# A change to a kernel

A Trainium2 kernel in Tile. Each change is traced through the code before it is run; then its result is given, and at the end why.

## The inputs

From the reference program:

~~~python
D_MODEL = 2048
BATCH = 1
SEQ = 512
DEPTH = 1
EXPAND = 2
D_MIX = EXPAND * D_MODEL
N_GROUPS = 4
GROUP = D_MIX // N_GROUPS
RWKV_HEAD = 64
RWKV_HEADS = GROUP // RWKV_HEAD
RWKV_LORA_W = 64
RWKV_LORA_A = 64
RWKV_GN_EPS = 64e-5
FOX_HEAD = 64
FOX_HEADS = GROUP // FOX_HEAD
GDN_HEAD = 128
GDN_HEADS = GROUP // GDN_HEAD
GDN_CONV = 4
GDN_CHUNK = 64
DIFF_HEAD = 64
DIFF_HEADS = GROUP // (2 * DIFF_HEAD)
Q_BLOCK = 128
NORM_EPS = 1e-6
N_RWKV = 3 * GROUP + RWKV_LORA_W + RWKV_LORA_A
N_FOX = 3 * GROUP + FOX_HEADS
N_GDN = 3 * GROUP + 2 * GDN_HEADS
N_DIFF = 3 * GROUP
N_IN = N_RWKV + N_FOX + N_GDN + N_DIFF + D_MIX
kernel_name = 'hybrid_rwkv7_fox_gdn_diff_block'
_first_inputs = setup_inputs
_narrow_inputs = setup_inputs
~~~

The reference program's inputs, by name, type and shape:

~~~text
x: float32 [1, 512, 2048]
norm_g: float32 [1, 2048]
w_in: float32 [1, 2048, 16544]
w_out: float32 [1, 4096, 2048]
rwkv_mu: float32 [1, 3200]
rwkv_w0: float32 [1, 1024]
rwkv_w_up: float32 [1, 64, 1024]
rwkv_a0: float32 [1, 1024]
rwkv_a_up: float32 [1, 64, 1024]
rwkv_k_k: float32 [1, 1024]
rwkv_k_a: float32 [1, 1024]
rwkv_r_k: float32 [1, 16, 64]
rwkv_ln_g: float32 [1, 1024]
rwkv_ln_b: float32 [1, 1024]
fox_q_g: float32 [1, 64]
fox_k_g: float32 [1, 64]
fox_f_b: float32 [1, 16]
gdn_conv: float32 [1, 4, 3072]
gdn_a_log: float32 [1, 8]
gdn_dt_bias: float32 [1, 8]
gdn_norm_g: float32 [1, 128]
diff_q_g: float32 [1, 64]
diff_k_g: float32 [1, 64]
diff_lq1: float32 [1, 64]
diff_lk1: float32 [1, 64]
diff_lq2: float32 [1, 64]
diff_lk2: float32 [1, 64]
diff_subln_g: float32 [1, 128]
~~~

## The kernel

This version passes the check below. Parts that the changes do not touch are left out, as marked.

~~~python
import heapq
import math
from contextlib import ExitStack
import concourse.bass as bass
import concourse.tile as tile
from concourse import mybir
from concourse._compat import with_exitstack
from concourse.masks import make_identity
F32 = mybir.dt.float32
F32R = mybir.dt.float32r
BF16 = mybir.dt.bfloat16
I32 = mybir.dt.int32
AF = mybir.ActivationFunctionType
ALU = mybir.AluOpType
AX = mybir.AxisListType
PSUM = bass.MemoryType.PSUM
DRAM = bass.MemoryType.DRAM
P = 128
T = 512
NT = T // P
D = 2048
KT = D // P
G = 1024
NJ = G // P
C = 64
NCH = T // C
MT = 4 * NJ
# ... lines 28 to 33 left out
BIG = 1.0e30
SLACK = 1.2
PRIO_CHAIN = 0
PRIO_W = 1_000_000
PRIO_EVAC = 2_000_000
PRIO_MIX = 4_000_000
PRIO_FILL = 6_000_000
PRIO_GEMM = 8_000_000
@with_exitstack
def hybrid_kernel(ctx: ExitStack, tc: tile.TileContext, ins, out, steps=tuple(range(NJ)), ydbg=None, tail=True):
    nc = tc.nc
    TT = nc.vector.tensor_tensor
    TS = nc.vector.tensor_scalar
    STT = nc.vector.scalar_tensor_tensor
    ACT = nc.scalar.activation
    pe = [0.0]
    def MM(o, a, b, **kw):
        n, m = math.prod(b.shape[1:]), math.prod(a.shape[1:])
        if a.dtype == F32:
            pe[0] += 4 * max(n, m, 32) / 2400
        else:
            pe[0] += max(n, 256 if a.dtype == F32R else 128) / 2400
        return nc.tensor.matmul(o, a, b, **kw)
    def transpose(o, a):
        pe[0] += 0.108
        return nc.tensor.transpose(o, a, ident)
    prio = {}
    def band(base):
        for b, (lo, hi) in list(prio.items()):
            if band.cur == b:
                prio[b] = (lo, tc.cur_priority)
        band.cur = base
        tc.cur_priority = prio.setdefault(base, (base, base))[1]
# ... lines 67 to 70 left out
    cp = ctx.enter_context(tc.tile_pool(name="cp", bufs=1))
    wp = ctx.enter_context(tc.tile_pool(name="wp", bufs=1))
    dr = ctx.enter_context(tc.tile_pool(name="dr", bufs=1, space=DRAM))
    pa = ctx.enter_context(tc.tile_pool(name="pa", bufs=1, space=PSUM))
# ... lines 75 to 77 left out
    def bank(tag, name, hold):
        n = len(banks[tag])
        held[name] = tag, taken[tag] % n
        banks[tag][taken[tag] % n] = pe[0] + SLACK * hold
        taken[tag] += 1
        return pa.tile([P, T], F32, name=name, tag=tag, bufs=n)
    def release(name, wait):
        tag, i = held[name]
        banks[tag][i] = pe[0] + SLACK * wait
    def free(tag, n=1):
        while True:
            b = banks[tag]
            t = max(b[(taken[tag] + i) % len(b)] for i in range(n))
            if t <= pe[0]:
                return
            yield min(t - pe[0], 1.0)
# ... lines 94 to 97 left out
    def until(*what):
        while what not in done:
            yield 0.5
    def pacc(name):
        return bank("acc", name, 0.0)
    def psc(name, hold=2.0):
        return bank("sc", name, hold)
    def ptr(name, hold=2.0):
        return bank("tr", name, hold)
    def ppo(name, hold=2.0):
        return bank("po", name, hold)
    hp_cm = tc.tile_pool(name="hp", bufs=1, side="right")
    hp = hp_cm.__enter__()
    xp_cm = tc.tile_pool(name="xp", bufs=1)
    mp = xp_cm.__enter__()
    band(PRIO_W)
    ident = cp.tile([P, P], F32, name="ident")
    make_identity(nc, ident)
    identb = cp.tile([P, P], BF16, name="identb")
    nc.vector.tensor_copy(identb, ident)
    def rsqrt_in(src, y, q, h):
        TS(y.bitcast(I32), src.bitcast(I32), 1, None, op0=ALU.logical_shift_right)
        TS(y.bitcast(I32), y.bitcast(I32), -1.0, float(0x5F3759DF), op0=ALU.mult, op1=ALU.add)
        TS(h, src, -0.5, None, op0=ALU.mult)
        for _ in range(3):
            TT(q, y, y, op=ALU.mult)
            TT(q, q, h, op=ALU.mult)
            STT(y, q, 1.5, y, op0=ALU.add, op1=ALU.mult)
    def rsqrt(pool, src, n, user, j):
        y, q, h = [pool.tile([P, n], F32, name=f"{v}_{user}{j}", tag=f"{v}_{user}", bufs=1)
                   for v in ("rsy", "rsq", "rsh")]
        rsqrt_in(src, y, q, h)
        return y
    w_in_v = w_in.rearrange("(k p) n -> p k n", p=P)
    def load_tm(wr, part, ca, cb):
        wv = wr.rearrange("p (k n) -> p k n", n=256)
        ks = slice(part * 4, part * 4 + 4)
        nc.sync.dma_start(wv[:, :, 0:P], w_in_v[:, ks, ca:ca + P])
        nc.sync.dma_start(wv[:, :, P:256], w_in_v[:, ks, cb:cb + P])
    def mm_tm(accs, t, part, wh, wl, ks=range(4)):
        o = accs[t // 2][:, (t % 2) * 256:(t % 2) * 256 + 256]
        ts_ = slice(t * P, (t + 1) * P)
        for k4 in ks:
            k = part * 4 + k4
            sl = slice(k4 * 256, (k4 + 1) * 256)
            MM(o, hh[:, k, ts_], wh[:, sl], start=(k == 0 and t % 2 == 0), stop=False)
            MM(o, hl[:, k, ts_], wh[:, sl], start=False, stop=False)
            MM(o, hh[:, k, ts_], wl[:, sl], start=False, stop=(k == KT - 1 and t % 2 == 1))
    hh = hp.tile([P, KT, T], F32R, name="hh")
    hl = hp.tile([P, KT, T], F32R, name="hl")
    xs = [mp.tile([P, D], F32, name=f"x{t}") for t in range(NT)]
    gB = mp.tile([P, D], F32, name="gB")
    w0 = []
    def load_x(t):
        nc.sync.dma_start(xs[t], x[t * P:(t + 1) * P, :])
    load_x(0)
    nc.scalar.dma_start(gB, ins["norm_g"].to_broadcast([P, D]))
    load_x(1)
    for part in range(4):
        wr = wp.tile([P, 1024], F32, name=f"w0r{part}", tag="wr", bufs=2) if part < 2 else \
            mp.tile([P, 1024], F32, name=f"w0r{part}")
        load_tm(wr, part, FOX0 + 2 * G, DIFF0 + 2 * G)
        w0.append((wr, mp.tile([P, 1024], F32R, name=f"w0h{part}"), mp.tile([P, 1024], F32R, name=f"w0l{part}")))
# ... lines 161 to 163 left out
    ssx = mp.tile([P, NT], F32, name="ssx")
    for t in range(NT):
        band(PRIO_W)
        sq = mp.tile([P, D], F32, name=f"xsq{t}", tag="xsq", bufs=1)
        ACT(sq, xs[t], AF.Square, accum_out=ssx[:, t:t + 1])
        st = mp.tile([P, 4], F32, name=f"xst{t}", tag="xst", bufs=1)
        TS(st[:, 0:1], ssx[:, t:t + 1], 1.0 / D, 1e-6, op0=ALU.mult, op1=ALU.add)
        rsqrt_in(*[st[:, i:i + 1] for i in range(4)])
        for q in range(4):
            fs = slice(q * T, (q + 1) * T)
            STT(xs[t][:, fs], xs[t][:, fs], st[:, 1:2], gB[:, fs], op0=ALU.mult, op1=ALU.mult)
            ph = bank(("sc", "cr", "sc", "cg")[q], f"ph{t}_{q}", 0.0)
            for i in range(4):
# ... lines 177 to 180 left out
            nc.scalar.copy(dst, phv)
            TT(hl[:, 4 * q:4 * q + 4, t * P:(t + 1) * P], phv, dst.bitcast(F32), op=ALU.subtract)
        for part in range(4):
            wr, wh, wl = w0[part]
            if t == 0:
                band(PRIO_W)
                nc.scalar.copy(wh, wr)
                nc.gpsimd.tensor_tensor(wl, wr, wh.bitcast(F32), op=ALU.subtract)
            band(PRIO_GEMM)
            mm_tm(accs0, t, part, wh, wl)
    band(PRIO_W)
    ones = cp.tile([P, P], F32, name="ones")
    nc.gpsimd.memset(ones, 1.0)
    tri = cp.tile([P, P], F32, name="tri")
    nc.gpsimd.affine_select(out=tri, in_=ones, pattern=[[1, P]], compare_op=ALU.is_ge,
                            fill=0.0, base=0, channel_multiplier=-1)
    sgt = cp.tile([P, P], F32, name="sgt")
    nc.gpsimd.affine_select(out=sgt, in_=ones, pattern=[[-1, P]], compare_op=ALU.is_gt,
                            fill=0.0, base=0, channel_multiplier=1)
    zb = mp.tile([P, P], BF16, name="zb")
    nc.gpsimd.memset(zb, 0.0)
    negm_q = cp.tile([P, P], BF16, name="negm_q")
    nc.gpsimd.affine_select(out=negm_q, in_=zb, pattern=[[-1, P]], compare_op=ALU.is_ge,
                            fill=-BIG, base=0, channel_multiplier=1)
    negm_t = cp.tile([P, P], BF16, name="negm_t")
    nc.gpsimd.affine_select(out=negm_t, in_=zb, pattern=[[1, P]], compare_op=ALU.is_ge,
                            fill=-BIG, base=0, channel_multiplier=-1)
    mask2 = cp.tile([P, P], F32, name="mask2")
# ... lines 209 to 214 left out
    bones = cp.tile([P, P], F32, name="bones")
# ... lines 216 to 218 left out
    scanm = cp.tile([P, T], BF16, name="scanm")
    nc.gpsimd.memset(scanm, 1.0)
    nc.gpsimd.memset(scanm.rearrange("p (c t) -> p c t", t=C)[:, :, 0:1], 0.0)
    al = cp.tile([P, T], F32, name="al")
    disti = mp.tile([P, T], I32, name="disti")
# ... lines 224 to 228 left out
    mp_cm = tc.tile_pool(name="mp", bufs=1)
    mp = mp_cm.__enter__()
    lcp_cm = tc.tile_pool(name="lcp", bufs=1, side="right")
    lcp = lcp_cm.__enter__()
    wcount = [0]
    WN = 1024
    def wsplit(wr, n=WN):
        wh = wp.tile([P, WN], F32R, name=f"wh{wcount[0]}", tag="wh", bufs=3)
        wcount[0] += 1
        wl = wp.tile([P, WN], F32R, name=f"wl{wcount[0]}", tag="wl", bufs=3)
        nc.scalar.copy(wh[:, 0:n], wr[:, 0:n])
        TT(wl[:, 0:n], wr[:, 0:n], wh[:, 0:n].bitcast(F32), op=ALU.subtract)
        return wh, wl
    def wtile():
        return wp.tile([P, WN], F32, name=f"wr{wcount[0]}", tag="wr", bufs=2)
# ... lines 244 to 280 left out
            if part == 3:
                yield need
                band(PRIO_EVAC)
                evac(b, accs[b])
    ydr = [dr.tile([P, T], F32, name=f"ydr{m}") for m in range(MT)]
    def put_y(m, y):
        nc.sync.dma_start(ydr[m], y)
        if ydbg is not None:
            nc.sync.dma_start(ydbg[m], y)
    def mix(acc, i, dst):
        ACT(dst, acc, AF.Copy, scale=omu[:, i:i + 1])
        STT(dst[:, 1:T], acc[:, 0:T - 1], vec("rwkv_mu", i), dst[:, 1:T], op0=ALU.mult, op1=ALU.add)
    stage = wtile()
    rows1, rows2 = stage[:, 0:P], stage[:, P:2 * P]
    lq = stage[:, 2 * P:4 * P].rearrange("p (i f) -> p i f", f=C)
    lprod = stage[:, 4 * P:5 * P].rearrange("p (i f) -> p i f", f=C)
    nc.vector.memset(stage[:, 0:2 * P], 1.0)
    at = {}
    r = 0
    for name, n in (("rwkv_mu", 25), ("rwkv_w0", 8), ("rwkv_a0", 8), ("rwkv_k_k", 8), ("rwkv_k_a", 8),
                    ("rwkv_r_k", 8), ("rwkv_ln_g", 8), ("rwkv_ln_b", 8),
                    ("diff_subln_g", 1), ("gdn_norm_g", 1)):
        src = ins[name][0]
        if name == "rwkv_r_k":
            src = src.rearrange("h d -> (h d)")
        nc.sync.dma_start(rows1[r:r + n, :], src.rearrange("(n p) -> n p", p=P))
        at[name] = r
        r += n
    nc.sync.dma_start(rows2[0:96, :], ins["gdn_conv"][0].rearrange("k (n p) -> (k n) p", p=P))
    gains = ("fox_q_g", "fox_k_g", "diff_q_g", "diff_k_g")
    for i, name in enumerate(gains):
        nc.sync.dma_start(rows2[96 + i:97 + i, :].rearrange("p (h f) -> p h f", f=C),
                          ins[name][0:1, :].unsqueeze(1).to_broadcast([1, 2, C]))
    vec1 = cp.tile([P, P], F32, name="vec1")
    vec2 = cp.tile([P, P], F32, name="vec2")
    omu = cp.tile([P, 25], F32, name="omu")
    w0h = cp.tile([P, 16], F32, name="w0h")
    ka2 = cp.tile([P, 16], F32, name="ka2")
    gain = cp.tile([P, 4], F32, name="gain")
    sub8 = cp.tile([P, 1], F32, name="sub8")
    ls = cp.tile([P, 2], F32, name="ls")
    nlam = cp.tile([P, 1], F32, name="nlam")
    lo = cp.tile([P, T], F32, name="lo")
    fold = cp.tile([C, 32], F32, name="fold")
    beta = cp.tile([P, NT, 8], F32, name="beta")
    gg = cp.tile([P, NT * 8], F32, name="gg")
    gcs = cp.tile([P, NT * 8], F32, name="gcs")
    cdr = dr.tile([16, T], F32, name="cdr")
    gcd = dr.tile([NT, 8, P], F32, name="gcd")
    eg = cp.tile([P, 3, NT, 8], F32, name="eg")
    eg_neg = cp.tile([P, NT, 8], F32, name="eg_neg")
    alog = cp.tile([P, 8], F32, name="alog")
    nc.sync.dma_start(alog, ins["gdn_a_log"].to_broadcast([P, 8]))
    fbias = cp.tile([P, 24], F32, name="fbias")
    nc.sync.dma_start(fbias[:, 0:16], ins["fox_f_b"].to_broadcast([P, 16]))
    nc.sync.dma_start(fbias[:, 16:24], ins["gdn_dt_bias"].to_broadcast([P, 8]))
    for i, name in enumerate(("diff_lq1", "diff_lk1", "diff_lq2", "diff_lk2")):
        nc.sync.dma_start(lq[:, i, :], ins[name].to_broadcast([P, C]))
    def vec(name, i=0):
        return vec1[:, at[name] + i:at[name] + i + 1]
    def convw(tap, n):
        return vec2[:, tap * 24 + n:tap * 24 + n + 1]
    def constants():
        pv = ptr("pv")
        transpose(pv[:, 0:P], rows1)
        transpose(pv[:, P:2 * P], rows2)
        nc.vector.tensor_copy(vec1, pv[:, 0:P])
        nc.vector.tensor_copy(vec2, pv[:, P:2 * P])
        TS(omu, vec1[:, at["rwkv_mu"]:at["rwkv_mu"] + 25], -1.0, 1.0, op0=ALU.mult, op1=ALU.add)
        TS(w0h, vec1[:, at["rwkv_w0"]:at["rwkv_w0"] + 16], 0.5, None, op0=ALU.mult)
        TS(ka2[:, 0:8], vec1[:, at["rwkv_k_a"]:at["rwkv_k_a"] + 8], 0.5, None, op0=ALU.mult)
        TS(ka2[:, 8:16], ka2[:, 0:8], -1.0, 1.0, op0=ALU.mult, op1=ALU.add)
        nc.vector.tensor_copy(gain, vec2[:, 96:100])
        for i in (0, 2):
            TS(gain[:, i:i + 1], gain[:, i:i + 1], C ** -0.5, None, op0=ALU.mult)
        TS(sub8, vec("diff_subln_g"), 0.8, None, op0=ALU.mult)
        TT(lprod, lq[:, 0::2, :], lq[:, 1::2, :], op=ALU.mult)
        nc.vector.tensor_reduce(ls, lprod, axis=AX.X, op=ALU.add)
        ACT(ls, ls, AF.Exp)
        TT(nlam, ls[:, 1:2], ls[:, 0:1], op=ALU.subtract)
        TS(nlam, nlam, -(0.8 - 0.6 * math.exp(0.0)), None, op0=ALU.add)
    def gates_gemm():
        band(PRIO_W)
        wr = wtile()
        wv = wr[:, 0:512].rearrange("p (k n) -> p k n", n=32)
        nc.sync.dma_start(wv[:, :, 0:16], w_in_v[:, :, FOX0 + 3 * G:FOX0 + 3 * G + 16])
        nc.sync.dma_start(wv[:, :, 16:32], w_in_v[:, :, GDN0 + 3 * G:GDN0 + 3 * G + 16])
        whl = wp.tile([P, WN], F32R, name="whl", tag="wh", bufs=3)
        whv = whl.rearrange("p (k s n) -> p k s n", s=2, n=32)
        nc.scalar.copy(whv[:, :, 0, :], wv)
        TT(whv[:, :, 1, :], wv, whv[:, :, 0, :].bitcast(F32), op=ALU.subtract)
        band(PRIO_GEMM)
        acc_g = pacc("acc_gates")
        for k in range(KT):
            band(PRIO_GEMM)
            sl = slice(k * C, (k + 1) * C)
            MM(acc_g[0:C, :], whl[:, sl], hh[:, k, :], start=(k == 0), stop=False)
            MM(acc_g[0:C, :], whl[:, sl], hl[:, k, :], start=False, stop=(k == KT - 1))
            yield
        return acc_g
    def gates(fab0):
        pf = ptr("pf")
        for t in range(NT):
            MM(pf[:, t * 32:(t + 1) * 32], fab0[:, t * P:(t + 1) * P], fold, start=True, stop=True)
        fab = mp.tile([P, NT, 32], F32, name="fab", tag="at", bufs=4)
        pfv = pf[:, 0:128].rearrange("p (t n) -> p t n", n=32)
        TT(fab[:, :, 0:24], pfv[:, :, 0:24], fbias.unsqueeze(1).to_broadcast([P, NT, 24]), op=ALU.add)
        ACT(beta, pfv[:, :, 24:32], AF.Tanh, scale=0.5)
        TS(beta, beta, 0.5, 0.5, op0=ALU.mult, op1=ALU.add)
        fa = fab[:, :, 0:24]
        e1 = mp.tile([P, NT, 24], F32, name="e1", tag="at", bufs=4)
        STT(e1, fa, -1.0, fa, op0=ALU.mult, op1=ALU.min)
        ACT(e1, e1, AF.Exp)
        e2 = mp.tile([P, NT, 24], F32, name="e2", tag="at", bufs=4)
        TS(e2, e1, 2.0, None, op0=ALU.add)
        nc.vector.reciprocal(e2, e2)
        TT(e1, e1, e2, op=ALU.mult)
        s2 = mp.tile([P, NT, 24], F32, name="s2", tag="tmp", bufs=2)
        TT(s2, e1, e1, op=ALU.mult)
        TS(e2, s2, 1.0 / 17, None, op0=ALU.mult)
        for kk in range(7, 0, -1):
            STT(e2, e2, 1.0 / (2 * kk + 1), s2, op0=ALU.add, op1=ALU.mult)
        STT(e2, e2, 1.0, e1, op0=ALU.add, op1=ALU.mult)
        lf = mp.tile([P, NT, 24], F32, name="lf", tag="at", bufs=4)
        TS(lf[:, :, 0:16], fa[:, :, 0:16], 0.0, None, op0=ALU.min)
        STT(lf[:, :, 0:16], e2[:, :, 0:16], -2.0, lf[:, :, 0:16], op0=ALU.mult, op1=ALU.add)
        TS(lf[:, :, 16:24], fa[:, :, 16:24], 0.0, None, op0=ALU.max)
        STT(lf[:, :, 16:24], e2[:, :, 16:24], 2.0, lf[:, :, 16:24], op0=ALU.mult, op1=ALU.add)
        ACT(alog, alog, AF.Exp)
        STT(lf[:, :, 16:24], lf[:, :, 16:24], -1.0, alog.unsqueeze(1).to_broadcast([P, NT, 8]),
            op0=ALU.mult, op1=ALU.mult)
        lf_c = mp.tile([P, NT, 16], F32, name="lf_c", tag="at", bufs=4)
        nc.vector.tensor_copy(lf_c, lf[:, :, 0:16])
        nc.vector.tensor_copy(gg.rearrange("p (t h) -> p t h", h=8), lf[:, :, 16:24])
        yield 7.0
        yield from free("tr")
        pcs = ptr("pcs", 1.0e9)
        for t in range(NT):
            o = pcs[:, t * 16:(t + 1) * 16]
            for s in range(t):
                MM(o, ones, lf_c[:, s, :], start=(s == 0), stop=False)
            MM(o, tri, lf_c[:, t, :], start=(t == 0), stop=True)
        for i, m in enumerate((tri, sgt, ones)):
            MM(pcs[:, 64 + 32 * i:96 + 32 * i], m, gg, start=True, stop=True)
        nc.vector.tensor_copy(gcs, pcs[:, 64:96])
        cf = mp.tile([P, NT, 16], F32, name="cf", tag="at", bufs=4)
        nc.vector.tensor_copy(cf, pcs[:, 0:64].rearrange("p (t h) -> p t h", h=16))
        yield 1.2
        yield from free("sc")
        pct = psc("pct")
        for t in range(NT):
            MM(pct[0:16, t * P:(t + 1) * P], cf[:, t, :], ident, start=True, stop=True)
        MM(pct[32:64, 0:P], gcs, ident, start=True, stop=True)
        gct = mp.tile([C, P], F32, name="gct", tag="at", bufs=4)
        nc.vector.tensor_copy(gct[32:64], pct[32:64, 0:P])
        nc.gpsimd.dma_start(gcd.rearrange("t h s -> (t h) s"), gct[32:64])
        ncf = mp.tile([16, T], F32, name="ncf", tag="at", bufs=4)
        ACT(ncf, pct[0:16, :], AF.Copy, scale=-1.0)
        nc.scalar.dma_start(cdr, ncf)
        ACT(eg, pcs[:, 64:160].rearrange("p (i t h) -> p i t h", i=3, h=8), AF.Exp)
        TS(eg_neg, eg[:, 0], -1.0, None, op0=ALU.mult)
        release("pcs", 2.0)
        done.add(("gates",)); print("AT",round(pe[0]),("gates",))
    c1 = 0.5 * math.exp(-0.5)
    def rwkv_evac(j, i, acc):
        s = "rkv"[i]
        if s == "v":
            t = mp.tile([P, T], F32, name=f"rw_{s}{j}", tag="bon", bufs=2)
        else:
            t = lcp.tile([P, T], F32, name=f"rw_{s}{j}", tag="lc", bufs=8)
        mix(acc, 8 * i + j, t)
        return t
    def rwkv_local(j, res, st):
        rm, km, vm = res["r"], res["k"], res["v"]
        js = slice(j * P, (j + 1) * P)
        lw_up = res["up"]
        yield from until("solved", j - 1)
        yield from free("sc", 2)
        pw = psc(f"pw{j}", 2.5)
        MM(pw, lw_up[0:C, :], lo[0:C, :], start=True, stop=True)
        pw2 = psc(f"pa{j}", 2.5)
        MM(pw2, lw_up[C:P, :], lo[C:P, :], start=True, stop=True)
        lw = lcp.tile([P, T], F32, name=f"lw{j}", tag="lc", bufs=8)
        ACT(lw, pw, AF.Tanh, scale=0.5, bias=w0h[:, j:j + 1])
        ta = lcp.tile([P, T], F32, name=f"ta{j}", tag="lc", bufs=8)
        ACT(ta, pw2, AF.Tanh, scale=0.5, bias=w0h[:, 8 + j:9 + j])
        TS(lw, lw, -c1, -c1, op0=ALU.mult, op1=ALU.add)
        yield 1.2
# ... lines 469 to 472 left out
        E1 = lcp.tile([P, NCH, C + 1], F32, name=f"E1_{j}", tag="lc", bufs=8)
        nc.gpsimd.memset(E1[:, :, 0:1], 1.0)
        ACT(E1[:, :, 1:C + 1], lwv, AF.Exp)
        Wc = mp.tile([P, NCH], F32, name=f"Wc{j}", tag="Wc", bufs=2)
        nc.gpsimd.tensor_copy(Wc, E1[:, :, C])
        E2 = lcp.tile([P, T], F32, name=f"E2_{j}", tag="lc", bufs=8)
        ACT(E2, lw, AF.Exp, scale=-1.0)
        yield 1.2
        kk = lcp.tile([P, T], F32, name=f"kk{j}", tag="lc", bufs=8)
        ACT(kk, km, AF.Copy, scale=vec("rwkv_k_k", j))
        cv = lambda t: t.rearrange("p (c t) -> p c t", t=C)
        BK = mp.tile([P, NCH, 2, C], F32, name=f"BK{j}", tag="BK", bufs=1)
        t1 = lcp.tile([P, T], F32, name=f"t1_{j}", tag="lc", bufs=8)
        STT(t1, ta, 1.0, E2, op0=ALU.add, op1=ALU.mult)
        STT(BK[:, :, 0, :], cv(t1), -0.5, cv(kk), op0=ALU.mult, op1=ALU.mult)
        TS(ta, ta, ka2[:, j:j + 1], ka2[:, 8 + j:9 + j], op0=ALU.mult, op1=ALU.add)
        TT(ta, ta, km, op=ALU.mult)
        ACT(km, km, AF.Square, scale=vec("rwkv_k_k", j))
        TT(BK[:, :, 1, :], cv(ta), cv(E2), op=ALU.mult)
        STT(ta, rm, vec("rwkv_r_k", j), ta, op0=ALU.mult, op1=ALU.mult)
        yield 5.0
        yield from free("tr")
# ... lines 495 to 497 left out
        nr = mp.tile([P, NT, 2], F32, name=f"nr{j}", tag="nr", bufs=1)
        TS(nr, pn[:, 0:8].rearrange("p (t h) -> p t h", h=2), 1e-6, None, op0=ALU.add)
        nc.vector.reciprocal(nr, nr)
        NV = mp.tile([P, NCH, 2], F32, name=f"NV{j}", tag="NV", bufs=2)
# ... lines 502 to 506 left out
        blk = dr.tile([NB, 32, 32], F32, name=f"blk{j}", tag="blk", bufs=2)
        st.update(AR=AR, ET=ET, BKt=BKt, ZV=ZV, W=Wc, bon=vm, blk=blk)
        for q in range(2):
            yield from until("rwkv_half", j - 1, q)
            qs = slice(4 * q, 4 * q + 4)
            A_ = mp.tile([P, 4, 2, C], F32, name=f"AR{j}_{q}", tag=f"AR{q}", bufs=1)
# ... lines 513 to 516 left out
            E_ = mp.tile([P, 4, 2, P], F32, name=f"ET{j}_{q}", tag=f"ET{q}", bufs=1)
# ... lines 518 to 523 left out
            for i in range(4):
                for h in range(2):
                    STT(E_[:, i, h, :], pse[h][:, i * P:(i + 1) * P], NV[:, 4 * q + i, h:h + 1], mask2,
                        op0=ALU.mult, op1=ALU.mult)
            for h in range(2):
                rs = slice(32 * h, 32 * h + 32)
                b0 = 16 * h + 8 * q
                nc.gpsimd.dma_start(blk[b0:b0 + 8].rearrange("c s t -> s c t"),
                                    E_[rs, :, :, rs].rearrange("p c h t -> p (c h) t"))
            AR.append(A_)
            ET.append(E_)
# ... lines 535 to 537 left out
            B_ = mp.tile([P, 4, 2, C], F32, name=f"BKt{j}_{q}", tag=f"BKt{q}", bufs=1)
# ... lines 539 to 542 left out
            TT(B_.rearrange("p c h t -> p (c h) t"), pt.rearrange("p (g t) -> p g t", t=C),
               NV[:, qs].rearrange("p c h -> p (c h)").unsqueeze(2).to_broadcast([P, 8, C]), op=ALU.mult)
            BKt.append(B_)
            if q:
# ... lines 547 to 552 left out
        for q in range(2):
            Z_ = mp.tile([P, 4, P], F32, name=f"ZV{j}_{q}", tag=f"ZV{q}", bufs=1)
# ... lines 555 to 560 left out
        MM(pb, bones, ta, start=True, stop=True)
        TT(vm, pb, vm, op=ALU.mult)
        done.add(("rwkv_local", j)); print("AT",round(pe[0]),("rwkv_local", j))
    def rwkv_chain(j, st, XT):
        yt = mp.tile([P, NT, P], F32, name=f"yt{j}", tag="yt", bufs=1)
        Sb = mp.tile([P, P], F32, name=f"Sb{j}", tag="Sb", bufs=1)
        nc.gpsimd.memset(Sb, 0.0)
        Wc = st["W"]
        for c in range(NCH):
            AR, ET, BKt, ZV = (st[n][c // 4][:, c % 4] for n in ("AR", "ET", "BKt", "ZV"))
            X = XT[c // 4][:, 2 * (c % 4):2 * (c % 4) + 2]
# ... lines 572 to 579 left out
            rs = mp.tile([C, P], F32, name=f"rs{j}_{c}", tag="rs", bufs=1)
            band(PRIO_CHAIN)
            nc.vector.tensor_copy(rs, ps[0:C, 0:P])
            band(PRIO_MIX)
            for h in range(2):
                hs = slice(h * C, (h + 1) * C)
                MM(ps[0:C, P + h * C:P + (h + 1) * C], X[:, h, :], rs[:, hs], start=True, stop=True)
            yield 1.4
            band(PRIO_CHAIN)
# ... lines 589 to 593 left out
            if c < NCH - 1:
                MM(ps[:, 2 * P:3 * P], BKt.rearrange("p h t -> p (h t)"), ZV, start=True, stop=True)
                band(PRIO_CHAIN)
                W = Wc[:, c:c + 1]
                tS = mp.tile([P, C], F32, name=f"tS{j}_{c}", tag="tS", bufs=1)
# ... lines 599 to 602 left out
                for h in range(2):
                    hs = slice(h * C, (h + 1) * C)
                    o = ps[hs, 2 * P + h * C:2 * P + (h + 1) * C]
                    if c:
                        STT(Sb[hs, hs], o, W[hs, :], tS[hs, :], op0=ALU.mult, op1=ALU.add)
                    else:
                        TS(Sb[hs, hs], o, W[hs, :], None, op0=ALU.mult)
# ... lines 610 to 615 left out
        mu = mp.tile([P, 8], F32, name=f"gm{j}", tag="gm", bufs=1)
        nc.vector.tensor_reduce(mu, yg, axis=AX.X, op=ALU.add)
        TS(mu, mu, 1.0 / C, None, op0=ALU.mult)
        TT(yg, yg, mu.unsqueeze(2).to_broadcast([P, 8, C]), op=ALU.subtract)
        sq = mp.tile([P, T], F32, name=f"ysq{j}", tag="tmp", bufs=2)
        ACT(sq, yt.rearrange("p t f -> p (t f)"), AF.Square)
# ... lines 622 to 624 left out
        rs_ = rsqrt(mp, mu, 8, "gn", j)
        TT(yg, yg, rs_.unsqueeze(2).to_broadcast([P, 8, C]), op=ALU.mult)
        yield 8.0
        yield from free("tr")
        pt = ptr(f"pY{j}")
        for t in range(NT):
            transpose(pt[:, t * P:(t + 1) * P], yt[:, t, :])
        y = mp.tile([P, T], F32, name=f"yr{j}", tag="tmp", bufs=2)
        ACT(y, pt, AF.Identity, scale=vec("rwkv_ln_g", j), bias=vec("rwkv_ln_b", j))
        TT(y, y, st["bon"], op=ALU.add)
        put_y(j, y)
        done.add(("bonus", j)); print("AT",round(pe[0]),("bonus", j))
    def gdn_evac(j, i, acc):
        s = "qkv"[i]
        n = 8 * i + j
        if s == "v":
            a = mp.tile([P, T], F32, name=f"gc_{s}{j}", tag="gc_v", bufs=1)
        else:
            a = mp.tile([P, T], F32, name=f"gc_{s}{j}", tag=f"gc_{s}", bufs=1)
        ACT(a, acc, AF.Copy, scale=convw(3, n))
        for d in (1, 2, 3):
            STT(a[:, d:T], acc[:, 0:T - d], convw(3 - d, n), a[:, d:T], op0=ALU.mult, op1=ALU.add)
        return a
    def gdn_silu(j, s, a):
        t = mp.tile([P, T], F32, name=f"gt_{s}{j}", tag="tmp", bufs=2)
        ACT(t, a, AF.Tanh, scale=0.5)
        STT(a, t, 1.0, a, op0=ALU.add, op1=ALU.mult)
    def gdn_sums(j, s, pt):
        sq = mp.tile([P, T], F32, name=f"gsq{s}{j}", tag="tmp", bufs=2)
        ss = mp.tile([P, NT], F32, name=f"gss{s}{j}", tag="gss", bufs=2)
        ACT(sq, pt, AF.Square)
        nc.vector.tensor_reduce(ss, sq.rearrange("p (t f) -> p t f", f=P), axis=AX.X, op=ALU.add)
        TS(ss, ss, 4e-6, None, op0=ALU.add)
        return ss
    def gdn_transposed(j, s, a):
        pt = ptr(f"pg{s}{j}", 3.0)
        for t in range(NT):
            transpose(pt[:, t * P:(t + 1) * P], a[:, t * P:(t + 1) * P])
        return pt
    def gdn_local(j, res):
        yield from until("gdn_chain", j - 1)
        GA = mp.tile([P, NT, 2, P], F32, name=f"GA{j}", tag="GA", bufs=1)
        Dm = GA[:, :, 1, :]
        nc.gpsimd.dma_start(Dm, gcd[:, j, :].unsqueeze(0).to_broadcast([P, NT, P]))
        gdn_silu(j, "v", res["v"])
        yield 2.5
        for c in range(NT):
            STT(Dm[:, c], Dm[:, c], gcs[:, c * 8 + j:c * 8 + j + 1], negm_t, op0=ALU.subtract, op1=ALU.add)
        ACT(Dm, Dm, AF.Exp)
        yield from until("gk", j)
        k2 = res["k"]
        gdn_silu(j, "k", k2)
        yield 7.0
        yield from free("tr")
        pt = gdn_transposed(j, "k", k2)
        KTs = mp.tile([P, NT, P], F32, name=f"KTs{j}", tag="KTs", bufs=1)
        nc.scalar.copy(KTs.rearrange("p t f -> p (t f)"), pt)
        ssk = gdn_sums(j, "k", pt)
        rk = rsqrt(mp, ssk, 4, "gk", j)
        sc = mp.tile([P, 4, NT], F32, name=f"gsc{j}", tag="gsc", bufs=2)
        nb, ks, vn_s, cq = sc[:, 0, :], sc[:, 1, :], sc[:, 2, :], sc[:, 3, :]
        TT(nb, rk, rk, op=ALU.mult)
        TT(nb, nb, beta[:, :, j], op=ALU.mult)
        TT(ks, nb, eg[:, 1, :, j], op=ALU.mult)
        TS(nb, nb, -1.0, None, op0=ALU.mult)
        STT(vn_s, ssk, 0.5, rk, op0=ALU.mult, op1=ALU.mult)
        TT(KTs, KTs, ks.unsqueeze(2).to_broadcast([P, NT, P]), op=ALU.mult)
        yield 5.0
        yield from until("gdn_out", j - 1)
        yield from free("tr")
        pt = gdn_transposed(j, "v", res["v"])
        vn = mp.tile([P, NT, P], F32, name=f"vn{j}", tag="vn", bufs=1)
        TT(vn, pt.rearrange("p (t f) -> p t f", f=P), vn_s.unsqueeze(2).to_broadcast([P, NT, P]), op=ALU.mult)
        yield from until("gq", j)
        q2 = res["q"]
        gdn_silu(j, "q", q2)
        yield 8.0
        for q in range(2):
            yield from free("sc")
            ps = psc(f"pK{j}_{q}", 2.5)
            for c in (2 * q, 2 * q + 1):
                cs = slice(c * P, (c + 1) * P)
                o = ps[:, (c % 2) * 256:(c % 2) * 256 + 256]
                MM(o[:, 0:P], k2[:, cs], k2[:, cs], start=True, stop=True)
                MM(o[:, P:2 * P], k2[:, cs], q2[:, cs], start=True, stop=True)
            for c in (2 * q, 2 * q + 1):
                o = ps[:, (c % 2) * 256:(c % 2) * 256 + 256]
                STT(GA[:, c], o.rearrange("p (i f) -> p i f", f=P), nb[:, c:c + 1],
                    GA[:, c, 1, :].unsqueeze(1).to_broadcast([P, 2, P]), op0=ALU.mult, op1=ALU.mult)
        return dict(q2=q2, k2=k2, KTs=KTs, vn=vn, GA=GA, cq=cq)
    def gdn_norms(j, q2, cq):
        yield from free("tr")
        rq = rsqrt(mp, gdn_sums(j, "q", gdn_transposed(j, "q", q2)), 4, "gq", j)
        TS(cq, rq, P ** -0.5, None, op0=ALU.mult)
    def gdn_chain(j, st, XG):
        q2, k2, KTs, vn, GA, cq = (st[n] for n in ("q2", "k2", "KTs", "vn", "GA", "cq"))
        ot = vn
        S = mp.tile([P, P], F32, name=f"Sg{j}", tag="Sg", bufs=1)
        for c in range(NT):
# ... lines 724 to 726 left out
            if c:
                MM(ps[:, 0:P], k2[:, cs], S, start=True, stop=True)
                MM(ps[:, P:2 * P], q2[:, cs], S, start=True, stop=True)
                rs = mp.tile([P, P], F32, name=f"grs{j}_{c}", tag="gs", bufs=4)
                band(PRIO_CHAIN)
                STT(rs, ps[:, 0:P], eg_neg[:, c, j:j + 1], vn[:, c, :], op0=ALU.mult, op1=ALU.add)
                band(PRIO_MIX)
            else:
                rs = vn[:, 0, :]
            yield 2.4
            MM(ps[:, 2 * P:3 * P], XG[:, c, :], rs, start=True, stop=True)
            Y = mp.tile([P, P], F32, name=f"gY{j}_{c}", tag="gs", bufs=4)
            band(PRIO_CHAIN)
# ... lines 740 to 745 left out
            if c < NT - 1:
                band(PRIO_CHAIN)
                if c:
                    STT(S, S, eg[:, 2, c, j:j + 1], ps[:, 0:P], op0=ALU.mult, op1=ALU.add)
                else:
                    nc.vector.tensor_copy(S, ps[:, 0:P])
                band(PRIO_MIX)
            if c:
                ACT(ot[:, c, :], ps[:, P:2 * P], AF.Copy, scale=eg[:, 0, c, j:j + 1])
                TT(ot[:, c, :], ot[:, c, :], ps[:, 3 * P:4 * P], op=ALU.subtract)
            else:
                TS(ot[:, c, :], ps[:, 3 * P:4 * P], -1.0, None, op0=ALU.mult)
            release(f"pG{j}_{c}", 3.0)
        done.add(("gdn_chain", j)); print("AT",round(pe[0]),("gdn_chain", j))
        sq = mp.tile([P, T], F32, name=f"osq{j}", tag="tmp", bufs=2)
        ACT(sq, ot.rearrange("p t f -> p (t f)"), AF.Square)
        so = mp.tile([P, NT], F32, name=f"gso{j}", tag="gso", bufs=2)
        nc.vector.tensor_reduce(so, sq.rearrange("p (t f) -> p t f", f=P), axis=AX.X, op=ALU.add)
        TT(so, so, cq, op=ALU.mult)
        TT(so, so, cq, op=ALU.mult)
# ... lines 766 to 769 left out
        TT(rr, rr, cq, op=ALU.mult)
        TT(ot, ot, rr.unsqueeze(2).to_broadcast([P, NT, P]), op=ALU.mult)
        yield 5.0
        yield from free("tr")
# ... lines 774 to 776 left out
        y = mp.tile([P, T], F32, name=f"yg{j}", tag="tmp", bufs=2)
# ... lines 778 to 780 left out
    NB = 48
    def inverses(j, ET, GA, blk, start_rwkv):
        for q in range(4):
            rs = slice(32 * q, 32 * q + 32)
            nc.gpsimd.dma_start(blk[32 + 4 * q:36 + 4 * q].rearrange("c s t -> s c t"), GA[rs, :, 0, rs])
        yield from until("BK", j)
        A = mp.tile([112, 32, 32], F32, name=f"bA{j}", tag="BK", bufs=1)
# ... lines 788 to 792 left out
        X = lcp.tile([112, 16, 32], F32, name=f"bX{j}", tag="lc", bufs=8)
# ... lines 794 to 797 left out
        pr = lcp.tile([112, 512], F32, name=f"bP{j}", tag="lc", bufs=8)
        for t in range(1, 32):
            band(PRIO_FILL)
            n, w = (t + 1) // 2, t + 1
            pv_ = pr[:, 0:n * w].rearrange("p (a b) -> p a b", b=w)
            TT(pv_, X[:, 0:n, 0:w], A[:, 0:w, t].unsqueeze(1).to_broadcast([112, n, w]), op=ALU.mult)
            nc.vector.tensor_reduce(X[:, 0:n, t], pv_, axis=AX.X, op=ALU.add)
            if t % 4 == 0:
                yield 2.4 + 0.06 * t
        xb = dr.tile([NB, 16, 2, 32], F32, name=f"xb{j}", tag="xb", bufs=2)
# ... lines 808 to 812 left out
        XT = [t[0:C, :, 0:C] for t in ETf]
        for q in range(2):
            for h in range(2):
                rs = slice(32 * h, 32 * h + 32)
                b0 = 16 * h + 8 * q
                nc.gpsimd.dma_start(XT[q][rs, :, rs], xb[b0:b0 + 8].rearrange("c s t -> s c t"))
        XG = GA[:, :, 0, :]
        for q in range(4):
            rs = slice(32 * q, 32 * q + 32)
            nc.gpsimd.dma_start(XG[rs, :, rs], xb[32 + 4 * q:36 + 4 * q].rearrange("c s t -> s c t"))
        yield 14.5
        yield from until("rwkv_local", j)
        XN = lcp.tile([P, 16, 32], F32, name=f"XN{j}", tag="lc", bufs=8)
        for q in range(2):
            nc.vector.transpose(XN[0:32, 8 * q:8 * q + 8], XT[q][0:32, :, 0:32])
        XNg = mp.tile([P, 4, 32], F32, name=f"XNg{j}", tag="gs", bufs=4)
        for b in range(2):
            rs = slice(64 * b, 64 * b + 32)
            nc.vector.transpose(XNg[rs], XG[rs, :, rs])
        yield 2.0
        yield from free("sc")
# ... lines 834 to 836 left out
        Gs = lcp.tile([P, 16, 32], F32, name=f"Gs{j}", tag="lc", bufs=8)
# ... lines 838 to 854 left out
        Gg = mp.tile([P, NT, 32], F32, name=f"Gg{j}", tag="gs", bufs=4)
# ... lines 856 to 859 left out
        XL = lcp.tile([C, NT, C], F32, name=f"XL{j}", tag="lc", bufs=8)
# ... lines 861 to 880 left out
        G2 = lcp.tile([P, NT, C], F32, name=f"G2{j}", tag="lc", bufs=8)
# ... lines 882 to 887 left out
    def qk_evac(j, kind):
        tiles = []
        def evac(b, acc):
            if b == 0:
                tiles.extend(mp.tile([P, NT, P], F32, name=f"{s}a{kind}{j}", tag="qa", bufs=2) for s in "qk")
                tiles.append(mp.tile([P, 16], F32, name=f"ss{kind}{j}", tag="ss", bufs=2))
            qa, ka, ss = tiles
            av = acc.rearrange("p (t s f) -> p t s f", t=2, s=2)
            sq = mp.tile([P, T], F32, name=f"sq{kind}{j}_{b}", tag="tmp", bufs=2)
            ACT(sq, acc, AF.Square)
            for s, dst in enumerate((qa, ka)):
                nc.scalar.copy(dst[:, 2 * b:2 * b + 2, :], av[:, :, s])
            nc.vector.tensor_reduce(ss[:, 8 * b:8 * b + 8], sq.rearrange("p (g f) -> p g f", f=C),
                                    axis=AX.X, op=ALU.add)
        return tiles, evac
    def qk_heads(j, ev, kind):
        qa, ka, ss = ev
        gi = 0 if kind == "fox" else 2
        TS(ss, ss, 1.0 / C, 1e-6, op0=ALU.mult, op1=ALU.add)
        rs = rsqrt(mp, ss, 16, "qk", f"{kind}{j}")
        yield 3.0
        rv = rs.rearrange("p (t s h) -> p t s h", t=NT, s=2)
        for s, dst in enumerate((qa, ka)):
            dv = dst.rearrange("p t (h f) -> p t h f", f=C)
            TT(dv, dv, rv[:, :, s].unsqueeze(3).to_broadcast([P, NT, 2, C]), op=ALU.mult)
        yield 1.2
        QS = mp.tile([P, 2, T], F32R, name=f"QS{kind}{j}", tag="QS", bufs=1)
        KD = mp.tile([P, 2, T], F32R, name=f"KD{kind}{j}", tag="KD", bufs=1)
        KL = mp.tile([P, T], F32R, name=f"KL{kind}{j}", tag="KL", bufs=1)
        halves = slice(0, C), slice(C, P)
        for s, src in enumerate((qa, ka)):
# ... lines 919 to 922 left out
            for h in range(2):
# ... lines 924 to 927 left out
                if s:
                    ACT(KD[other, h], pt[hs], AF.Copy, scale=g)
                STT(KL[hs] if s else QS[other, h], pt[hs], g, big.bitcast(F32), op0=ALU.mult, op1=ALU.subtract)
            yield 2.0
        yield 4.0
        done.add((kind + "_qk", j)); print("AT",round(pe[0]),(kind + "_qk", j))
        return QS, KD, KL
    def scores(qk, qi, name, biases, masked):
        QS, KD, KL = qk
# ... lines 937 to 945 left out
        for h in range(2):
# ... lines 947 to 949 left out
            mx = mp.tile([P, 1], F32, name=f"mx{name}_{h}", tag="mx", bufs=4)
            pr = mp.tile([P, T], F32, name=f"pr{name}_{h}", tag="at", bufs=4)
            sm = mp.tile([P, 1], F32, name=f"sm{name}_{h}", tag="sm", bufs=4)
# ... lines 953 to 957 left out
    def transposed(pr, qi, name):
        yield from free("tr")
        pt = ptr(f"pP{name}")
        for kt in range(qi + 1):
            transpose(pt[:, kt * P:(kt + 1) * P], pr[:, kt * P:(kt + 1) * P])
        kv = (qi + 1) * P
        nc.scalar.copy(pr[:, 0:kv], pt[:, 0:kv])
        yield 1.8
    def blocks(scored, weighted):
        cur = yield from scored(0)
        yield 3.5
        for qi in range(NT):
            nxt = (yield from scored(qi + 1)) if qi < NT - 1 else None
            yield 2.0 if nxt else 3.5
            yield from weighted(qi, cur)
            cur = nxt
    def fox(j, ev, values, nb):
# ... lines 975 to 977 left out
        V = values[0][:, :, 0:P]
        yield from free("po")
        po = ppo(f"po{j}", 1.0e9)
        def scored(qi):
            kv = (qi + 1) * P
            res = yield from scores(qk, qi, f"f{j}_{qi}", [nb[:, h, 0:kv] for h in range(2)], False)
            for pr, sm in res:
                nc.vector.reciprocal(sm, sm)
                TS(pr[:, 0:kv], pr[:, 0:kv], sm, None, op0=ALU.mult)
            return res
        def weighted(qi, res):
            for h, (pr, _) in enumerate(res):
                yield from transposed(pr, qi, f"f{j}_{qi}_{h}")
                for kt in range(qi + 1):
                    MM(po[h * C:(h + 1) * C, qi * P:(qi + 1) * P], V[:, kt, h * C:(h + 1) * C],
                       pr[:, kt * P:(kt + 1) * P], start=(kt == 0), stop=(kt == qi))
        yield from blocks(scored, weighted)
        y = mp.tile([P, T], F32, name=f"yf{j}", tag="at", bufs=4)
# ... lines 996 to 999 left out
    def diff(j, ev, V):
# ... lines 1001 to 1005 left out
        s0 = mp.tile([P, NT], F32, name=f"s0_{j}", tag="s0", bufs=2)
        def scored(qi):
            kv = (qi + 1) * P
            (p0, sm0), (p1, sm1) = yield from scores(qk, qi, f"d{j}_{qi}", [al[:, T - kv:T]] * 2, True)
            nc.vector.reciprocal(sm1, sm1)
            nc.vector.reciprocal(s0[:, qi:qi + 1], sm0)
            STT(sm1, sm1, nlam, sm0, op0=ALU.mult, op1=ALU.mult)
            STT(p0[:, 0:kv], p1[:, 0:kv], sm1, p0[:, 0:kv], op0=ALU.mult, op1=ALU.add)
            return p0
        def weighted(qi, p0):
            yield from transposed(p0, qi, f"d{j}_{qi}")
            for kt in range(qi + 1):
                MM(po[:, qi * P:(qi + 1) * P], p0[:, kt * P:(kt + 1) * P], V[:, kt, :],
                   start=(kt == 0), stop=(kt == qi))
        yield from blocks(scored, weighted)
        done.add(("values", j)); print("AT",round(pe[0]),("values", j))
        sq = mp.tile([P, T], F32, name=f"dsq{j}", tag="at", bufs=4)
        ACT(sq, po, AF.Square)
        od = mp.tile([P, NT, P], F32, name=f"od{j}", tag="at", bufs=4)
        nc.scalar.copy(od.rearrange("p t f -> p (t f)"), po)
        release(f"pd{j}", 2.5)
        so = mp.tile([P, NT], F32, name=f"dso{j}", tag="dso", bufs=2)
        nc.vector.tensor_reduce(so, sq.rearrange("p (t f) -> p t f", f=P), axis=AX.X, op=ALU.add)
        TT(so, so, s0, op=ALU.mult)
        TT(so, so, s0, op=ALU.mult)
# ... lines 1031 to 1033 left out
        TT(rr, rr, s0, op=ALU.mult)
        TT(od, od, rr.unsqueeze(2).to_broadcast([P, NT, P]), op=ALU.mult)
        yield 8.0
        yield from free("tr")
# ... lines 1038 to 1040 left out
        y = mp.tile([P, T], F32, name=f"yd{j}", tag="at", bufs=4)
# ... lines 1042 to 1046 left out
    def spawn(wait, gen):
        count[0] += 1
        heapq.heappush(threads, (pe[0] + SLACK * wait, count[0], gen))
    def gdn(j, res, local):
        yield from until("gates")
        gst = yield from gdn_local(j, res)
        done.add(("gdn_local", j)); print("AT",round(pe[0]),("gdn_local", j))
        spawn(4.0, gdn_norms(j, gst["q2"], gst["cq"]))
        yield 1.5
        yield from until("ET", j)
        XG = yield from inverses(j, local["ET"], gst["GA"], local["blk"],
                                 lambda XT: spawn(1.5, rwkv_chain(j, local, XT)))
        done.add(("inverses", j)); print("AT",round(pe[0]),("inverses", j))
        spawn(1.0, gdn_chain(j, gst, XG))
    def v_evac(V):
        def evac(b, acc):
            nc.scalar.copy(V[:, 2 * b:2 * b + 2, :].rearrange("p t f -> p (t f)"), acc)
        return evac
    first = [g * NJ + j for j in range(NJ // 2) for g in range(4)]
    gdr = {m: dr.tile([P, T], F32, name=f"gdr{m}") for m in first}
    early = first[:2] if tail else []
    second = [g * NJ + j for j in range(NJ // 2, NJ) for g in range(4)]
    def silu2(th, acc):
        ACT(th, acc, AF.Tanh, scale=0.5)
        STT(th, th, 1.0, acc, op0=ALU.add, op1=ALU.mult)
    def gated(pool, m, acc, tags, bufs):
        band(PRIO_EVAC)
        yv = pool.tile([P, T], F32, name=f"zy{m}", tag=tags[0], bufs=bufs)
        nc.scalar.dma_start(yv, ydr[m])
        th = pool.tile([P, T], F32, name=f"zt{m}", tag=tags[1], bufs=bufs)
        silu2(th, acc)
        STT(yv, th, 0.5, yv, op0=ALU.mult, op1=ALU.mult)
        return yv
    def new_v(j):
        return mp.tile([P, NT, 256], F32, name=f"V{j}", tag="V", bufs=1)
    def main():
        acc = yield from gemm_fm(LORA0, "lora")
        band(PRIO_EVAC)
        constants()
        mix(acc, 24, lo)
        ACT(lo[0:C, :], lo[0:C, :], AF.Tanh)
        acc = yield from gates_gemm()
        band(PRIO_EVAC)
        TT(fold, ident[0:C, 0:32], ident[0:C, 32:64], op=ALU.add)
        fab0 = mp.tile([C, T], F32, name="fab0", tag="tmp", bufs=2)
        nc.vector.tensor_copy(fab0, acc[0:C, :])
        spawn(1.0, gates(fab0))
        for j in steps:
            rres, gres = {}, {}
            band(PRIO_MIX)
            rres["up"] = mp.tile([P, P], F32, name=f"lw_up{j}", tag="lwu", bufs=1)
            js = slice(j * P, (j + 1) * P)
            nc.scalar.dma_start(rres["up"][0:C, :], ins["rwkv_w_up"][0][:, js])
            nc.scalar.dma_start(rres["up"][C:P, :], ins["rwkv_a_up"][0][:, js])
            for i, s_ in enumerate("rkv"):
                acc = yield from gemm_fm(R0 + i * G + j * P, f"{s_}{j}")
                yield ("rwkv_local", "rwkv_local", "bonus")[i], j - 1 - i // 2
                band(PRIO_EVAC)
                rres[s_] = rwkv_evac(j, i, acc)
            local = {}
            spawn(2.0, rwkv_local(j, rres, local))
            for i in (2, 1, 0):
                s_ = "qkv"[i]
                acc = yield from gemm_fm(GDN0 + i * G + j * P, f"g{s_}{j}")
                yield "gdn_chain" if i < 2 else "gdn_local", j - 1
                band(PRIO_EVAC)
                gres[s_] = gdn_evac(j, i, acc)
                done.add(("g" + s_, j)); print("AT",round(pe[0]),("g" + s_, j))
                if i == 2:
                    spawn(2.5, gdn(j, gres, local))
            yield "fox", j - 1
            band(PRIO_MIX)
            nb = mp.tile([P, 2, T], F32, name=f"nb{j}", tag="nb", bufs=1)
            nc.sync.dma_start(nb, cdr[2 * j:2 * j + 2].unsqueeze(0).to_broadcast([P, 2, T]))
            fev, evac = qk_evac(j, "fox")
            yield from gemm_tm(FOX0 + j * P, FOX0 + G + j * P, f"fqk{j}", evac, ("diff_qk", j - 1), True)
            values = []
            spawn(2.0, fox(j, fev, values, nb))
            if j == 0:
                V = V0
                for m in early:
                    acc = yield from gemm_fm(Z0 + m * P, f"z{m}")
                    band(PRIO_EVAC)
                    g = mp.tile([P, T], F32, name=f"zt{m}", tag="tmp", bufs=2)
                    silu2(g, acc)
                    nc.scalar.dma_start(gdr[m], g)
            else:
                V = new_v(j)
# ... lines 1135 to 1153 left out
    with tc.manual_schedule(engines={nc.tensor.engine}):
        ST=None
# ... lines 1156 to 1179 left out
    zp_cm = tc.tile_pool(name="zp", bufs=1, side="right")
    zp = zp_cm.__enter__()
    op_a = ctx.enter_context(tc.tile_pool(name="op_a", bufs=1))
    gh, gl = {}, {}
    def run(gen):
        while True:
            try:
                next(gen)
            except StopIteration as e:
                return e.value
    for m in second:
        acc = run(gemm_fm(Z0 + m * P, f"z{m}"))
        g = gated(zp, m, acc, ("zy", "zt"), 3)
        gh[m] = op_a.tile([P, T], F32R, name=f"gh{m}")
        gl[m] = op_a.tile([P, T], F32R, name=f"gl{m}")
        nc.scalar.copy(gh[m], g)
        TT(gl[m], g, gh[m].bitcast(F32), op=ALU.subtract)
    zp_cm.__exit__(None, None, None)
    hp_cm.__exit__(None, None, None)
    op_b = ctx.enter_context(tc.tile_pool(name="op_b", bufs=1, side="right"))
    band(PRIO_MIX)
    for m in first:
        gh[m] = op_b.tile([P, T], F32R, name=f"gh{m}")
        gl[m] = op_b.tile([P, T], F32R, name=f"gl{m}")
        gr = op_b.tile([P, T], F32, name=f"gr{m}", tag="gr", bufs=4)
        nc.gpsimd.dma_start(gr, gdr[m])
        if m in early:
            yv = op_b.tile([P, T], F32, name=f"yv{m}", tag="gr", bufs=4)
            nc.gpsimd.dma_start(yv, ydr[m])
            STT(gr, gr, 0.5, yv, op0=ALU.mult, op1=ALU.mult)
        nc.scalar.copy(gh[m], gr)
        TT(gl[m], gr, gh[m].bitcast(F32), op=ALU.subtract)
    w_out_v = w_out.rearrange("(g j p) n -> p g j n", p=P, g=4)
    x_v = x.rearrange("(t p) n -> p t n", p=P)
# ... lines 1214 to 1216 left out
    for nb in range(D // T):
# ... lines 1218 to 1237 left out
        for t in range(NT):
            band(PRIO_EVAC)
            xo = op_a.tile([P, T], F32, name=f"xo{nb}_{t}", tag="xo", bufs=6)
# ... lines 1241 to 1243 left out
_INS = ['x', 'norm_g', 'w_in', 'w_out', 'rwkv_mu', 'rwkv_w0', 'rwkv_w_up', 'rwkv_a0', 'rwkv_a_up', 'rwkv_k_k',
# ... lines 1245 to 1247 left out
def kernel(**inputs):
# ... lines 1249 to 1255 left out
    for name in _INS:
        a = _np.ascontiguousarray(inputs[name])
        arrays[f"in_{name}"] = a
        aps[name] = nc.dram_tensor(f"in_{name}", a.shape, _mybir.dt.from_np(a.dtype), kind="ExternalInput").ap()
    o = nc.dram_tensor("out_0", inputs["x"].shape, F32, kind="ExternalOutput").ap()
# ... lines 1261 to 1265 left out
~~~

## The check

Each version is built for the chip and then run in the instruction-level simulator with its race detector on. The run must end, and the outputs must be finite and agree with the reference within bounds. A version can fail by a data race, a semaphore race, a deadlock, NaN or inf, wrong values, a read of memory that it has not written, or a refusal by the build. The simulator fills memory that was never written with NaN and refuses most reads of bytes that still belong to an earlier tile. Tile gives a tile its slot at its first write; tiles of one tag take their slots in the order in which the code first writes them, while other ready work may be reordered; a deadlock over slots is found when the kernel is built.

## Change 1, to the kernel above

~~~diff
--- before.py
+++ after.py
@@ -321,10 +321,10 @@
     ls = cp.tile([P, 2], F32, name="ls")
     nlam = cp.tile([P, 1], F32, name="nlam")
     lo = cp.tile([P, T], F32, name="lo")
-    fold = cp.tile([C, 32], F32, name="fold")
     beta = cp.tile([P, NT, 8], F32, name="beta")
     gg = cp.tile([P, NT * 8], F32, name="gg")
     gcs = cp.tile([P, NT * 8], F32, name="gcs")
+    gcx = cp.tile([P, 4, NT * 8], F32, name="gcx")
     cdr = dr.tile([16, T], F32, name="cdr")
     gcd = dr.tile([NT, 8, P], F32, name="gcd")
     eg = cp.tile([P, 3, NT, 8], F32, name="eg")
@@ -379,6 +379,8 @@
             yield
         return acc_g
     def gates(fab0):
+        fold = mp.tile([C, 32], F32, name="fold", tag="at", bufs=4)
+        TT(fold, ident[0:C, 0:32], ident[0:C, 32:64], op=ALU.add)
         pf = ptr("pf")
         for t in range(NT):
             MM(pf[:, t * 32:(t + 1) * 32], fab0[:, t * P:(t + 1) * P], fold, start=True, stop=True)
@@ -422,7 +424,18 @@
             MM(o, tri, lf_c[:, t, :], start=(t == 0), stop=True)
         for i, m in enumerate((tri, sgt, ones)):
             MM(pcs[:, 64 + 32 * i:96 + 32 * i], m, gg, start=True, stop=True)
-        nc.vector.tensor_copy(gcs, pcs[:, 64:96])
+        for b in range(4):
+            rs = slice(32 * b, 32 * b + 32)
+            MM(pcs[rs, 160:192], tri[rs, rs], gg[rs], start=True, stop=True)
+        nc.vector.tensor_copy(gcs, pcs[:, 160:192])
+        for b in range(4):
+            rs = slice(32 * b, 32 * b + 32)
+            nc.vector.tensor_copy(gcx[rs, b, :], gcs[rs])
+            if b:
+                ks = slice(0, 32 * b)
+                o = pcs[ks, 192 + 32 * b:224 + 32 * b]
+                MM(o, sgt[ks, ks], gg[ks], start=True, stop=True)
+                TS(gcx[ks, b, :], o, -1.0, None, op0=ALU.mult)
         cf = mp.tile([P, NT, 16], F32, name="cf", tag="at", bufs=4)
         nc.vector.tensor_copy(cf, pcs[:, 0:64].rearrange("p (t h) -> p t h", h=16))
         yield 1.2
@@ -669,7 +682,10 @@
         gdn_silu(j, "v", res["v"])
         yield 2.5
         for c in range(NT):
-            STT(Dm[:, c], Dm[:, c], gcs[:, c * 8 + j:c * 8 + j + 1], negm_t, op0=ALU.subtract, op1=ALU.add)
+            for b in range(4):
+                bs = slice(32 * b, 32 * b + 32)
+                STT(Dm[:, c, bs], Dm[:, c, bs], gcx[:, b, c * 8 + j:c * 8 + j + 1], negm_t[:, bs],
+                    op0=ALU.subtract, op1=ALU.add)
         ACT(Dm, Dm, AF.Exp)
         yield from until("gk", j)
         k2 = res["k"]
@@ -1087,7 +1103,6 @@
         ACT(lo[0:C, :], lo[0:C, :], AF.Tanh)
         acc = yield from gates_gemm()
         band(PRIO_EVAC)
-        TT(fold, ident[0:C, 0:32], ident[0:C, 32:64], op=ALU.add)
         fab0 = mp.tile([C, T], F32, name="fab0", tag="tmp", bufs=2)
         nc.vector.tensor_copy(fab0, acc[0:C, :])
         spawn(1.0, gates(fab0))
~~~

### Trace

1. The diff, hunk by hunk.
- Constants: `fold` leaves pool `cp`. `gcx`, `[P, 4, NT * 8]` = `[128, 4, 32]` F32, enters it with bufs=1.
- Head of `gates`: `fold` becomes an `mp` tile of tag `at` (4 slots), written by a `TT` from `ident`.
- `pcs` part: `gcs` now comes from four 32-row matmuls into columns 160:192. `gcx` is filled by copies from `gcs`, and by `TS` from matmuls into columns 224:320.
- `gdn_local`: the decay subtraction is cut into four 32-column blocks, with `gcx[:, b, ...]` as the scalar.
- `main`: the old `TT(fold, ...)` goes.

2. Space. `gcx` takes 4 × 32 × 4 = 512 bytes per partition and `fold` gave back 32 × 4 = 128. The growth is 384 bytes, and a total cannot be formed from the printed lines.

3. Can the extra `at` tile deadlock? The first writes in `gates` run `fold`, `fab`, `e1`, `e2`, `lf`, `lf_c`, `cf`, `gct`, `ncf`. The fifth, `lf`, can take the slot of `fold`, whose last readers are the four `MM(pf[...], ..., fold, ...)`. Those feed `pfv` and come before `fab`, so they never wait on `lf`. `lf_c` can take the slot of `fab`, last read by `TS(lf[:, :, 16:24], fa[:, :, 16:24], ...)`, earlier in the code. `cf` can take the slot of `e1`, finished at the last `e2` step. No cycle appears among these. The tile is `[64, 32]`, smaller than the tag's `[P, T]` tiles, so the slot does not grow.

4. Who writes `fold` before its first read? `TT(fold, ident[0:C, 0:32], ident[0:C, 32:64], op=ALU.add)` now stands directly before the matmuls. `ident` was built at the start. Tile draws that dependency.

5. Are the new `pcs` columns in range and in one bank? The earlier groups use 0:64 and 64:160, the latter from `64 + 32 * i` with i = 0, 1, 2. The local sums use 160:192. The suffix sums use 192 + 32b to 224 + 32b, so 224:256, 256:288 and 288:320 for b = 1, 2, 3. All lie below 512 columns of one 2 KiB bank.

6. Do the new `start=True` matmuls damage a group? The PSUM page of the Trainium skill says that such a matmul clears bits over the bank in the quadrants written, not data. Every earlier group in `pcs` has already issued its `stop=True` matmul and TensorE matmuls complete in program order. Each new group is one matmul with `start=True, stop=True`. Nothing accumulates after a clear, so the values stay.

7. Can two row tiles collide in that bank? For the local sums, b = 0, 1, 2, 3 uses rows 32b and output partitions 32b, so four different quadrants. The skill's measured error concerns one bank × quadrant, and it finds different quadrants clean for engine pairs. Its tiling quotation is stricter about row tiles in one bank, so this is not wholly closed by the skill. The suffix matmuls start at row 0 and come after `nc.vector.tensor_copy(gcs, pcs[:, 160:192])`, whose bank access Tile serializes against them. A residual doubt stays with the four local matmuls only.

8. Are the operands legal? Start partitions 0, 32, 64 and 96 match the skill's tile positions, and stationary and moving operands start together. `TS(gcx[ks, b, :], o, -1.0, ...)` reads PSUM on VectorE, which is allowed. `tensor_copy(gcx[rs, b, :], gcs[rs])` stays in its quadrant. In the `STT`, both tensor inputs start at partition 0.

9. Is the arithmetic meant to be right? Write L for the sum within a 32-row block. `tri` holds 1 where column ≥ row, so `gcs[t]` = L(t). `sgt` holds 1 where row > column, so for s < 32b the suffix matmul yields the sum of gg over s+1 to 32b − 1, and `gcx` holds its negative. `gcd` now carries L(t), since it is made by transposing `gcs`. With t in block b, L(t) plus that suffix is the decay from s to t. For s inside block b it is L(t) − L(s). For upper-triangular entries the algebra agrees with the old difference.

10. Which rows of `gcx` get written? Trip by trip:
- b = 0: `gcx[0:32, 0]` by the copy, and no `TS` since `if b:` is false.
- b = 1: `gcx[32:64, 1]` by the copy, `gcx[0:32 , 1]` by the `TS`, so rows 0:64.
- b = 2: rows 64:96 and 0:64, so rows 0:96.
- b = 3: rows 96:128 and 0:96, so all 128.

Missing are rows 32:128 of b = 0, rows 64:128 of b = 1 and rows 96:128 of b = 2. The name is new, and the diff has no memset or other write to it, so no left-out line can supply those bytes.

11. Does anything read them? `STT(Dm[:, c, bs], Dm[:, c, bs], gcx[:, b, c * 8 + j:c * 8 + j + 1], negm_t[:, bs], ...)` takes the scalar on all 128 partitions. For j = 0, c = 0, b = 0, partitions 32 to 127 use `gcx[32:128, 0, 0]`. The same holds for c = 3, b = 2, on partitions 96 to 127 at index 24. Only b = 3 is fully covered.

12. Does the mask remove the effect? Entries with s above block b are where `negm_t` is −1e30, since it keeps 0 only for column ≥ row. The mask is added: (Dm − gcx) + (−1e30). `gcx` is a `cp` tile with bufs=1 in a pool opened first and kept, so no earlier tile's data is shown there. Its unwritten words hold the NaN fill. NaN plus −1e30 is NaN, and `ACT(Dm, Dm, AF.Exp)` gives NaN by the ScalarE page's special result for exp. The old code had finite values there, which became 0.

13. How far does it spread? `STT(GA[:, c], ..., GA[:, c, 1, :]...)` multiplies by Dm, so the lower blocks of both halves of `GA` become NaN. The consuming matmuls in `gdn_chain` and `inverses` are partly left out, but the NaN already exists on the way, at the first `STT` of j = 0.

14. The remaining reader of `gcs` shown is the transpose into `gcd`, fully written. `eg` still reads `pcs[:, 64:160]`, the full sums, so the chain factors keep their meaning. The removal in `main` drops no wait written by hand.

15. Weighing. The row-tile question of step 7 is possible at most. The unwritten rows of `gcx` are read on every schedule, and an additive mask cannot cancel the NaN they hold. The cause is a read of bytes never written, but no earlier tile owns them, so the simulator's fill should surface as NaN in `Dm` and then in `GA`. The forecast is a failure by NaN on the way, with the never-written read as the close alternative name for it.

Verdict before the run: it produces NaN or inf (chance of passing: 3 in 100).

### Result

The version read memory that it had not written, or went out of bounds.

~~~text
RuntimeError: Attempt to read data for sbuf tensor gcx_610 (id: 61) accessed memory that's partially uninitialized
~~~

## Trying a fix

Steps 10 and 11 found it: the `gcx` of the message has unwritten rows 32:128, 64:128 and 96:128 for b = 0, 1, 2, which the new `STT` reads as scalars. The repair must supply finite values there; one zero fill at the allocation covers all three.

~~~diff
--- before.py
+++ after.py
@@ -326,4 +326,5 @@
     gcs = cp.tile([P, NT * 8], F32, name="gcs")
     gcx = cp.tile([P, 4, NT * 8], F32, name="gcx")
+    nc.gpsimd.memset(gcx, 0.0)
     cdr = dr.tile([16, T], F32, name="cdr")
     gcd = dr.tile([NT, 8, P], F32, name="gcd")
~~~

The fill writes all of `gcx` before the copies and the `TS` replace the useful rows, and Tile orders those overlapping writes. In the blocks left at zero, `Dm` minus 0 plus -1e30 stays near -1e30, so `Exp` gives 0 as the old code did. No tile or slot is added. The remaining risk is a fault hidden so far: a value error from a left-out reader of `gcs`, or trouble with the four local matmuls of step 7. Chance of passing: 88 in 100.

The patched version passed the check.

The run confirms that a zero fill at the allocation closes the refused read of `gcx`; the patched version was not run on a chip. It cures the fault: the zeros are finite, so the added −1e30 holds and `Exp` gives 0. All of the change stays. The cost is a second write of rows that the loop fills anyway and a wait on the fill. By the code, a fill in `gates` before the first `for b in range(4):` would also serve; that version was not run.

## Why change 1 failed

The rule comes from the check: the simulator refuses a per-partition scalar read, like that of this `STT`, of bytes that were never written, and a mask added afterwards cannot make that read legal. Before the change, `nc.vector.tensor_copy(gcs, pcs[:, 64:96])` filled every scalar that the `STT` took. On a chip the result depends on what those words hold: finite values small beside 1e30 are masked away, while NaN is not; not run.

The trace in hindsight. Steps 10 and 11 decided it: the coverage count and the full-height scalar read both hold.

Step 15 is false in "the simulator's fill should surface as NaN in `Dm` and then in `GA`" and in naming "a failure by NaN on the way": the simulator refused the read of `gcx` before any NaN was reported. The verdict "it produces NaN or inf" is false with it; the close alternative that step 15 named is what happened.

Step 13 is false for this run in "the NaN already exists on the way, at the first `STT` of j = 0": that `STT` is the only code that reads `gcx`, and the read was refused, so no NaN reached `Dm` or `GA`.

The patched version keeps the four local matmuls and passed. That leaves step 7's doubt about four row tiles in one bank open for a chip.

To carry over. When a per-partition scalar table is split into blocks and filled by row ranges, add up the rows written for each block against the partitions the consuming instruction reads; an additive mask applied afterwards does not make the unwritten rows a legal read.
